# A change to a kernel

A Trainium2 kernel in raw Bass. Each change is traced through the code before it is run; then its result is given, and at the end why.

## The inputs

From the reference program:

~~~python
D_MODEL = 1024
BATCH = 1
SEQ = 256
DEPTH = 2
DEC_BATCH = 8
DEC_SEQ = 4
PAST_LEN = 2048
PAGE_SIZE = 128
CHUNK = 128
N_GROUPS_A = 8
D_A = 1024
GROUP_A = D_A // N_GROUPS_A
D_B = 1024
CONV_W = 3
D_PLE = 256
N_KEYS = 128
N_EXPERTS = N_KEYS * N_KEYS
PEER_HEADS = 8
D_QUERY = 256
D_HALF = D_QUERY // 2
TOPK = 16
PEER_BLOCK = 256
EPS = 1e-6
D_IN = 2 * D_A + 3 * D_B + 2 * D_MODEL
kernel_name = 'hybrid_gmlp_shortconv_peer_decoder_step'
_drawn_inputs = setup_inputs
def setup_inputs(seed: int = 0) -> dict:
    key = jax.random.key(seed)
    ks = jax.random.split(key, 32)
    f32 = jnp.float32
    nrm = lambda k, s, sc: (jax.random.normal(k, s, f32) * sc).astype(f32)
    gain = lambda k, s: 1.0 + 0.02 * jax.random.normal(k, s, f32)
    return {
        'x_prompt': nrm(ks[0], (BATCH, SEQ, D_MODEL), 1.0),
        'x_sample': nrm(ks[1], (DEC_BATCH, DEC_SEQ, D_MODEL), 1.0),
        'state_conv': nrm(ks[2], (DEPTH, DEC_BATCH, CONV_W - 1, D_B), 1.0),
        'p_prompt': nrm(ks[3], (DEPTH, BATCH, SEQ, D_PLE), 1.0),
        'p_sample': nrm(ks[4], (DEPTH, DEC_BATCH, DEC_SEQ, D_PLE), 1.0),
        'ln1': gain(ks[5], (DEPTH, D_MODEL)),
        'w_in': nrm(ks[6], (DEPTH, D_MODEL, D_IN), D_MODEL ** -0.5),
        'ln_v': gain(ks[7], (DEPTH, D_A)),
        'w_s': nrm(ks[8], (DEPTH, N_GROUPS_A, CHUNK, CHUNK), CHUNK ** -0.5),
        'b_s': gain(ks[9], (DEPTH, N_GROUPS_A, CHUNK)),
        'conv_w': nrm(ks[10], (DEPTH, CONV_W, D_B), CONV_W ** -0.5),
        'w_a': nrm(ks[11], (DEPTH, D_A, D_MODEL), D_A ** -0.5),
        'w_b': nrm(ks[12], (DEPTH, D_B, D_MODEL), D_B ** -0.5),
        'w_o': nrm(ks[13], (DEPTH, D_MODEL, D_MODEL), D_MODEL ** -0.5),
        'ln2': gain(ks[14], (DEPTH, D_MODEL)),
        'w_q': nrm(ks[15], (DEPTH, D_MODEL, PEER_HEADS * D_QUERY), D_MODEL ** -0.5),
        'k1': nrm(ks[16], (DEPTH, N_KEYS, D_HALF), D_HALF ** -0.5),
        'k2': nrm(ks[17], (DEPTH, N_KEYS, D_HALF), D_HALF ** -0.5),
        'u_tab': nrm(ks[18], (DEPTH, N_EXPERTS, D_MODEL), D_MODEL ** -0.5),
        'v_tab': nrm(ks[19], (DEPTH, N_EXPERTS, D_MODEL), PEER_HEADS ** -0.5),
        'ln3': gain(ks[20], (DEPTH, D_MODEL)),
        'w_pg': nrm(ks[21], (DEPTH, D_MODEL, D_MODEL), D_MODEL ** -0.5),
        'w_ple': nrm(ks[22], (DEPTH, D_PLE, D_MODEL), D_PLE ** -0.5),
        'ln_f': gain(ks[23], (D_MODEL,)),
    }
def setup_inputs(seed=0):
    import zlib
    import numpy as np
    out = dict(_drawn_inputs(seed))
    spreads = {}
    factors = {'ln3': 19.532, 'ln_f': 8.435}
    for name, (base, spread) in spreads.items():
        noise = np.random.default_rng([zlib.crc32(name.encode()), seed]).standard_normal(out[name].shape)
        drawn = base * np.exp(spread * noise) if base else spread * noise
        out[name] = __import__('jax').numpy.asarray(drawn.astype(out[name].dtype))
    for name, factor in factors.items():
        out[name] = (out[name] * factor).astype(out[name].dtype)
    return out
~~~

## The kernel

This version passes the check below. Parts that the changes do not touch are left out, as marked.

~~~python
import concourse.bass as bass
from concourse import mybir
from contextlib import ExitStack
P = 128
DEPTH = 2
D = 1024
C = D // P
SEQ, DEC_B, DEC_S = 256, 8, 4
DEC = DEC_B * DEC_S
T = SEQ + DEC
CHUNK = 128
GROUPS = 8
HEADS = 8
KEYS = 128
TOPK = 16
D_PLE = 256
CP = D_PLE // P
EPS = 1e-6
TT = 96
NT = T // TT
ROUTES = NT * HEADS
EXT = 2 + SEQ + DEC_B * (2 + DEC_S)
SEGS = ["v", "u", "c", "x", "b", "ga", "gb"]
Q_IN = 0
Q_A = 14
Q_B = 16
Q_O = 18
Q_Q = 20
Q_U = 24
Q_V = Q_U + KEYS // 4
Q_PG = Q_V + KEYS // 4
Q_PLE = Q_PG + 2
QUADS = Q_PLE + 1
UNITS = 4 * QUADS
U_TOP = 12
U_ONLY = 2
U_MIX = KEYS // 4 - U_TOP - U_ONLY
E_MIX = 4 * (U_TOP + U_ONLY)
EVACS = UNITS - KEYS
NORMS = 4
PREPS = 7
F32 = mybir.dt.float32
F32R = mybir.dt.float32r
U32 = mybir.dt.uint32
ALU = mybir.AluOpType
ACT = mybir.ActivationFunctionType
AX = mybir.AxisListType
LOWEST = -3.0e38
def hybrid_trunk(nc, stream, x_in, pe_in, conv_in, gains_in, ws_in, ws_blk_in, bias_in, keys_in,
                 y_out, conv_out, v_out):
    ctx = ExitStack()
    with ctx:
        def sb(name, shape, dt, where=ctx):
            return where.enter_context(nc.sbuf_tensor(name, shape, dt))
        def sem(name):
            return ctx.enter_context(nc.semaphore(name))
        raw = sb("raw", [P, 4, D], F32)
        w_hi = sb("w_hi", [P, 2, D], F32R)
        w_lo = sb("w_lo", [P, 2, D], F32R)
        h_hi = sb("h_hi", [P, C, T], F32R)
        h_lo = sb("h_lo", [P, C, T], F32R)
        gains = sb("gains", [P, DEPTH, 8, C], F32)
        iota = sb("iota", [P, P], F32)
        ident = sb("ident", [P, P], F32)
        ones = sb("ones", [P, P], F32)
        eps = sb("eps", [P, 1], F32)
        routeT = sb("routeT", [P, 3, T], F32)
        hot1 = sb("hot1", [P, 4, P], F32)
        hot2 = sb("hot2", [P, 4, P], F32)
        act_u = sb("act_u", [P, 2, T], F32)
# ... lines 71 to 84 left out
        after = sb("after", [P, C, 2 + 2 * DEC_B], F32, mixer)
        mixer.close()
        routing = ExitStack()
        scores = sb("scores", [TT, ROUTES, 2, KEYS], F32, routing)
        row = sb("row", [TT, 2, KEYS], F32, routing)
        top = sb("top", [TT, TOPK], F32, routing)
        cut = sb("cut", [TT, 2, KEYS], F32, routing)
        cand = sb("cand", [TT, TOPK, TOPK], F32, routing)
        cand2 = sb("cand2", [TT, TOPK, TOPK], F32, routing)
        hit = sb("hit", [TT, 2, TOPK, TOPK], F32, routing)
        best = sb("best", [TT, 2, TOPK], F32, routing)
        besti = sb("besti", [TT, 2, TOPK], U32, routing)
        bestf = sb("bestf", [TT, 2, TOPK], F32, routing)
        pick = sb("pick", [TT, TOPK], U32, routing)
        pick2 = sb("pick2", [TT, 2, TOPK], U32, routing)
        pickf = sb("pickf", [TT, 2, TOPK], F32, routing)
        route = sb("route", [TT, 3, ROUTES, TOPK], F32, routing)
        total = sb("total", [TT, ROUTES], F32, routing)
        keys = sb("keys", [P, 2, KEYS], F32, routing)
        routing.close()
        front.close()
        mat = sb("mat", [P, KEYS, T], F32)
        sq = ext[:, :, 0:T]
        ps = ctx.enter_context(nc.psum_tensor("ps", [P, 8, 512], F32))
        x_keep = nc.dram_tensor("x_keep", (P, C * T), F32, kind="Internal").ap()
        raw_in = [sem(f"raw_in{j}") for j in range(4)]
        hi = sem("hi")
        lo = sem("lo")
        mm = sem("mm")
        evac = sem("evac")
        passed = sem("passed")
# ... lines 116 to 134 left out
        mix_ok = sem("mix_ok")
# ... lines 136 to 140 left out
        s_used = sem("s_used")
# ... lines 142 to 146 left out
        ex_ok = sem("ex_ok")
        rt_w = sem("rt_w")
        rT_ok = sem("rT_ok")
        rT_in = sem("rT_in")
        one_ok = sem("one_ok")
        hot_ok = sem("hot_ok")
        g_ok = sem("g_ok")
        g_used = sem("g_used")
        au_used = sem("au_used")
        m_hi = sem("m_hi")
        m_lo = sem("m_lo")
        block = ctx.enter_context(nc.Block())
        def flat(ap):
            return ap.rearrange("p a b -> p (a b)")
        def sample(ap):
            return ap.rearrange("p c (b s) -> p c b s", b=DEC_B)
        def unit_ap(tensor, k):
            return tensor[:, bass.ds(k, 1), :].rearrange("p o n -> p (o n)")
        @block.sync
        def _(sp):
            quads = stream.rearrange("(q j) p n -> j q p n", j=4)
            for j in range(4):
                sp.dma_start(raw[:, j, :], quads[j, 0]).then_inc(raw_in[j], 16)
            with sp.Fori(1, DEPTH * QUADS) as q:
                free = [sp.snap(q * 4 + (j - 3)) for j in range(4)]
                for j in range(4):
                    src = quads[j][bass.ds(q, 1)].rearrange("o p n -> (o p) n")
                    sp.wait_ge(lo, free[j])
                    sp.dma_start(raw[:, j, :], src).then_inc(raw_in[j], 16)
        @block.gpsimd
        def _(pool):
            pool.dma_start(gains[:, :, :, :], gains_in).then_inc(gains_got, 16)
            pool.dma_start(x[:, :, :], x_in).then_inc(x_got, 16)
            pool.iota(iota[:, :], [[1, P]], base=0, channel_multiplier=0,
                      allow_small_or_imprecise_dtypes=True).then_inc(const_pool, 1)
            pool.wait_ge(const_dve, 3)
            pool.affine_select(ident[:, :], ident[:, :], [[-1, P]], ALU.is_equal, 0.0, base=0,
                               channel_multiplier=1).then_inc(const_pool, 1)
            with pool.Fori(0, DEPTH) as L:
# ... lines 186 to 189 left out
                pool.dma_start(ws[:, :, :], ws_in[bass.ds(L, 1)].rearrange("o p g t -> (o p) g t")
                               ).then_inc(mixw_got, 16)
                pool.dma_start(bias[:, :, :], bias_in[bass.ds(L, 1)]).then_inc(mixw_got, 16)
                pool.dma_start(prev[:, :, :, :].rearrange("p c b s -> p (c b s)"),
                               conv_in[bass.ds(L, 1)].rearrange("o p c b s -> (o p) (c b s)")
# ... lines 195 to 211 left out
                pool.sem_inc(passed, 1)
                pool.dma_start(conv_out[bass.ds(L, 1)].rearrange("o p c s -> (o p) (c s)"),
                               flat(after[:, :, :])).then_inc(out_c, 16)
                pool.wait_ge(s_used, L * GROUPS + GROUPS)
                pool.sem_inc(passed, 1)
                pool.dma_start(keys[:, :, :], keys_in[bass.ds(L, 1)].rearrange("o p h k -> (o p) h k")
                               ).then_inc(keys_got, 16)
                pool.wait_ge(x_new, L * 3 + 2)
                pool.sem_inc(passed, 1)
                pool.dma_start(x_keep, flat(x[:, :, :])).then_inc(kept, 16)
                pool.wait_ge(rT_in, L + 1)
                pool.sem_inc(passed, 1)
                pool.memset(mat[:, E_MIX:KEYS, :], 1.0).then_inc(one_ok, 1)
                pool.wait_ge(m_lo, L * KEYS + KEYS)
                pool.sem_inc(passed, 1)
                pool.dma_start(flat(x[:, :, :]), x_keep).then_inc(back, 16)
                pool.dma_start(z[:, 0:CP, :], pe_in[bass.ds(L, 1)].rearrange("o p c t -> (o p) c t")
                               ).then_inc(pe_got, 16)
# ... lines 230 to 236 left out
        def _(act):
            for _ in range(4):
                act.nop().then_inc(evac, 1)
            act.wait_ge(const_dve, 3)
            act.wait_ge(x_got, 16)
            with act.Fori(0, DEPTH) as L:
                q0 = act.snap(L * QUADS)
                u0 = act.snap(L * UNITS)
                def split(q, j):
                    act.wait_ge(raw_in[j], (q0 + q) * 16 + 16)
                    act.activation(w_hi[:, j % 2, :], raw[:, j, :], ACT.Copy).then_inc(hi, 1)
                def step(q, j, last=False):
                    act.wait_ge(mm, u0 + q * 4 + (j + 1))
                    if not last:
                        split(q + (j + 2) // 4, (j + 2) % 4)
                def segment(q_first, quads, evacuate):
                    with act.Fori(0, quads) as i:
                        for j in range(4):
                            step(i + q_first, j)
                            evacuate(i, j).then_inc(evac, 1)
                def squares(n, src):
                    act.activation(sq, src, ACT.Square).then_inc(sq_ok, 1)
                def mean_root(n):
                    act.wait_ge(ss_ok, L * NORMS + n)
                    act.activation(root[:, :], ps[:, 4, 0:T], ACT.Sqrt, bias=eps[:, 0:1],
                                   scale=1.0 / D).then_inc(rt_ok, 1)
                def upper(dst, src):
                    act.activation(dst, src, ACT.Copy).then_inc(op_hi, 1)
                def to_z(first, func):
                    def evacuate(i, j):
                        return act.activation(unit_ap(z, i * 4 + (first + j)), ps[:, j, 0:T], func)
                    return evacuate
# ... lines 269 to 296 left out
                segment(Q_B, 2, to_z(16, ACT.Copy))
                act.wait_ge(mix_ok, L + 1)
                upper(h_hi[:, :, :], t_op[:, :, :])
                segment(Q_O, 2, to_z(24, ACT.Copy))
# ... lines 301 to 307 left out
                for g in range(ROUTES // 2):
                    act.wait_ge(sc_ok, L * (ROUTES // 2) + (g + 1))
                    act.activation(scores[:, 2 * g:2 * g + 2, :, :].rearrange("p a b k -> p (a b k)"),
                                   ps[0:TT, 4 + g % 4, :], ACT.Copy).then_inc(sc_in, 1)
                def to_mat(i, j):
                    return act.activation(unit_ap(mat, i * 4 + j), ps[:, j, 0:T], ACT.Gelu_apprx_tanh)
                act.wait_ge(kept, L * 16 + 16)
                segment(Q_U, U_TOP, to_mat)
                act.wait_ge(top_ok, L + 1)
                act.activation(route[:, 2, :, :].rearrange("p r k -> p (r k)"),
                               route[:, 2, :, :].rearrange("p r k -> p (r k)"), ACT.Exp).then_inc(ex_ok, 1)
                def to_mat2(i, j):
                    return act.activation(unit_ap(mat, i * 4 + (4 * U_TOP + j)), ps[:, j, 0:T],
                                          ACT.Gelu_apprx_tanh)
                segment(Q_U + U_TOP, U_ONLY, to_mat2)
                with act.Fori(0, U_MIX) as i:
                    for j in range(4):
                        step(i + (Q_U + U_TOP + U_ONLY), j)
                        act.wait_ge(au_used, L * (4 * U_MIX) + i * 4 + (j + 1))
                        act.activation(act_u[:, j % 2, :], ps[:, j, 0:T], ACT.Gelu_apprx_tanh).then_inc(evac, 1)
                def mat_upper(e, j):
                    act.activation(h_hi[:, j, :], unit_ap(mat, e), ACT.Copy).then_inc(m_hi, 1)
                act.wait_ge(au_used, L * (4 * U_MIX) + (4 * U_MIX + 2))
                act.wait_ge(g_used, L * (T // 4) + (T // 4 + 2))
                mat_upper(0, 0)
                mat_upper(1, 1)
                with act.Fori(0, KEYS // 4 - 1) as i:
# ... lines 335 to 349 left out
                for j in range(4):
                    step(Q_PLE, j, last=(j >= 2))
                    for k in range(2):
                        a = act.activation(z[:, 16 + 2 * j + k, :], ps[:, (2 * j + k) % 4, 0:T], ACT.Copy)
                    a.then_inc(evac, 1)
            act.wait_ge(x_new, DEPTH * 3 + 1)
            act.activation(sq, x[:, :, :], ACT.Square).then_inc(sq_ok, 1)
            act.wait_ge(ss_ok, DEPTH * NORMS + 1)
            act.activation(root[:, :], ps[:, 4, 0:T], ACT.Sqrt, bias=eps[:, 0:1], scale=1.0 / D).then_inc(rt_ok, 1)
        @block.vector
        def _(dve):
            dve.memset(ones[:, :], 1.0).then_inc(const_dve, 1)
            dve.memset(ident[:, :], 1.0).then_inc(const_dve, 1)
            dve.memset(eps[:, :], EPS).then_inc(const_dve, 1)
            for _ in range(2):
# ... lines 365 to 370 left out
            def norm(gain_of, n, src):
                dve.wait_ge(rt_ok, n)
                dve.reciprocal(root[:, :], root[:, :])
                dve.drain()
                for c in range(C):
                    t = dve.scalar_tensor_tensor(out=t_op[:, c, :], in0=src[:, c, :], scalar=gain_of(c),
                                                 in1=root[:, :], op0=ALU.mult, op1=ALU.mult)
                t.then_inc(nt_ok, 1)
                dve.drain()
            with dve.Fori(0, DEPTH) as L:
                u0 = dve.snap(L * UNITS)
                def split(q, j):
                    dve.wait_ge(hi, u0 + q * 4 + (j + 1))
                    dve.tensor_tensor(w_lo[:, j % 2, :], raw[:, j, :], w_hi[:, j % 2, :].bitcast(F32),
                                      ALU.subtract).then_inc(lo, 1)
                def ahead(q, j):
                    split(q + (j + 2) // 4, (j + 2) % 4)
                def segment(q_first, quads):
                    dve.sem_inc(passed, 1)
                    with dve.Fori(0, quads) as i:
                        for j in range(4):
                            ahead(i + q_first, j)
                def gain(kind):
                    return lambda c: gains[:, bass.ds(L, 1), kind, c:c + 1].rearrange("p o c -> p (o c)")
                def evacuated(quads):
                    dve.wait_ge(evac, L * EVACS + (4 + 4 * quads))
                def lower(n, dst, src, upper_half):
                    dve.wait_ge(op_hi, L * PREPS + n)
                    dve.tensor_tensor(dst, src, upper_half.bitcast(F32), ALU.subtract).then_inc(op_lo, 1)
# ... lines 400 to 425 left out
                N = EXT - 2
# ... lines 427 to 438 left out
                dve.tensor_tensor(sample(z[:, 32:40, SEQ:T]), sample(z[:, 32:40, SEQ:T]),
                                  sample(tap[:, :, 2 + SEQ:EXT])[:, :, :, 0:DEC_S], ALU.mult).then_inc(ab_ok, 1)
                dve.drain()
                segment(11, 3)
# ... lines 443 to 451 left out
                dve.wait_ge(out_v, L * 16 + 16)
                dve.tensor_tensor(t_op[:, :, :], z[:, 0:8, :], z[:, 16:24, :], ALU.add).then_inc(mix_ok, 1)
                lower(4, h_lo[:, :, :], t_op[:, :, :], h_hi[:, :, :])
                segment(Q_O, 2)
                evacuated(Q_O + 2)
                dve.tensor_tensor(x[:, :, :], x[:, :, :], z[:, 24:32, :], ALU.add).then_inc(x_new, 1)
                dve.drain()
                norm(gain(2), L * NORMS + 3, x)
                lower(5, h_lo[:, :, :], t_op[:, :, :], h_hi[:, :, :])
                segment(Q_Q, 4)
                def top16(dst, idx, src, spare):
                    dve.max(dst[:, 0:8], src)
                    dve.drain()
                    dve.max_index(idx[:, 0:8], dst[:, 0:8], src)
                    dve.match_replace(spare, dst[:, 0:8], src, LOWEST)
                    dve.drain()
                    dve.max(dst[:, 8:16], spare)
                    dve.drain()
                    dve.max_index(idx[:, 8:16], dst[:, 8:16], spare)
                def choose(r):
                    dve.tensor_copy(row[:, :, :], scores[:, bass.ds(r, 1), :, :].rearrange("p o h k -> p (o h) k"))
                    dve.drain()
                    for half in range(2):
                        top16(best[:, half, :], besti[:, half, :], row[:, half, :], cut[:, half, :])
                    dve.drain()
                    dve.tensor_copy(bestf[:, :, :], besti[:, :, :])
                    dve.tensor_tensor(cand[:, :, :], best[:, 0, :].unsqueeze(2).to_broadcast([TT, TOPK, TOPK]),
                                      best[:, 1, :].unsqueeze(1).to_broadcast([TT, TOPK, TOPK]), ALU.add)
                    dve.drain()
                    top16(top[:, :], pick[:, :], flat(cand[:, :, :]), flat(cand2[:, :, :]))
                    dve.drain()
                    dve.tensor_scalar(pick2[:, 0, :], pick[:, :], 4, None, ALU.logical_shift_right)
                    dve.tensor_scalar(pick2[:, 1, :], pick[:, :], 15, None, ALU.bitwise_and)
                    dve.drain()
                    dve.tensor_copy(pickf[:, :, :], pick2[:, :, :])
                    dve.drain()
                    for half in range(2):
                        dve.tensor_tensor(hit[:, half, :, :],
                                          pickf[:, half, :].unsqueeze(2).to_broadcast([TT, TOPK, TOPK]),
                                          iota[0:TT, 0:TOPK].unsqueeze(1).to_broadcast([TT, TOPK, TOPK]), ALU.is_equal)
                    dve.drain()
                    for half in range(2):
                        dve.tensor_tensor(hit[:, half, :, :], hit[:, half, :, :],
                                          bestf[:, half, :].unsqueeze(1).to_broadcast([TT, TOPK, TOPK]), ALU.mult)
                    dve.drain()
                    dve.tensor_reduce(route[:, 0:2, bass.ds(r, 1), :].rearrange("p h o k -> p h (o k)"),
                                      hit[:, :, :, :], AX.X, ALU.add)
                    dve.tensor_scalar(route[:, 2, bass.ds(r, 1), :].rearrange("p o k -> p (o k)"), top[:, :],
                                      top[:, 0:1], None, ALU.subtract)
                dve.wait_ge(sc_in, L * (ROUTES // 2) + ROUTES // 2)
                dve.sem_inc(passed, 1)
                with dve.Fori(0, U_TOP) as i:
                    for j in range(4):
                        ahead(i + Q_U, j)
                        if j % 2 == 1:
                            choose(i * 2 + j // 2)
                dve.drain().then_inc(top_ok, 1)
                segment(Q_U + U_TOP, 1)
                dve.wait_ge(ex_ok, L + 1)
                dve.tensor_reduce(total[:, :], route[:, 2, :, :], AX.X, ALU.add)
                dve.drain()
                dve.reciprocal(total[:, :], total[:, :])
                dve.drain()
                dve.tensor_tensor(route[:, 2, :, :], route[:, 2, :, :],
                                  total[:, :].unsqueeze(2).to_broadcast([TT, ROUTES, TOPK]), ALU.mult)
                dve.drain().then_inc(rt_w, 1)
                segment(Q_U + U_TOP + 1, U_ONLY - 1)
                dve.wait_ge(rT_ok, L + 1)
                for k in range(3):
                    dve.tensor_copy(routeT[:, k, :], ps[:, 4 + k, 0:T])
                dve.drain().then_inc(rT_in, 1)
                def one_hots(g):
                    for k in range(4):
                        def col(a):
                            return routeT[:, a, bass.ds(g * 4 + k, 1)]
                        dve.tensor_scalar(hot1[:, k, :], iota[:, :], col(0), col(2), ALU.is_equal, ALU.mult)
                        dve.tensor_scalar(hot2[:, k, :], iota[:, :], col(1), None, ALU.is_equal)
                    dve.drain().then_inc(hot_ok, 1)
                dve.wait_ge(one_ok, L + 1)
                dve.sem_inc(passed, 1)
                with dve.Fori(0, U_MIX) as i:
                    for j in range(4):
                        g = i * 4 + j
                        one_hots(g)
                        ahead(i + (Q_U + U_TOP + U_ONLY), j)
                        dve.wait_ge(evac, L * EVACS + g + (4 * (Q_U + U_TOP + U_ONLY) + 5))
                        tile = unit_ap(mat, i * 4 + (E_MIX + j))
                        dve.tensor_tensor(tile, tile, act_u[:, j % 2, :], ALU.mult).then_inc(au_used, 1)
                        dve.drain()
                        dve.wait_ge(g_ok, L * (T // 4) + g + 1)
                        part = mat[:, :, bass.ds(g * 4, 4)]
                        dve.tensor_tensor(part, part, ps[:, 4 + j % 2, :].rearrange("p (k e) -> p e k", k=4),
                                          ALU.mult).then_inc(g_used, 1)
                        dve.drain()
                def mat_lower(e, j):
                    dve.wait_ge(m_hi, L * KEYS + e + 1)
                    dve.tensor_tensor(h_lo[:, j, :], unit_ap(mat, e), h_hi[:, j, :].bitcast(F32),
                                      ALU.subtract).then_inc(m_lo, 1)
                mat_lower(0, 0)
                mat_lower(1, 1)
                with dve.Fori(0, KEYS // 4 - 1) as i:
                    for j in range(4):
                        ahead(i + Q_V, j)
                        mat_lower(i * 4 + (j + 2), (j + 2) % 4)
                for j in range(4):
                    ahead(Q_PG - 1, j)
                    if j < 2:
                        mat_lower(KEYS - 2 + j, j + 2)
                dve.wait_ge(mm, u0 + 4 * Q_PG)
                dve.wait_ge(back, L * 16 + 16)
                for c in range(C):
# ... lines 563 to 572 left out
                dve.drain()
                dve.tensor_tensor(x[:, :, :], x[:, :, :], z[:, 16:24, :], ALU.add).then_inc(x_new, 1)
                dve.drain()
            norm(lambda c: gains[:, 0, 7, c:c + 1], DEPTH * NORMS + 1, x)
        @block.tensor
        def _(pe):
            pe.wait_ge(const_dve, 3)
            pe.wait_ge(const_pool, 2)
            def sum_squares(n):
                pe.wait_ge(sq_ok, n)
                for c in range(C):
                    m = pe.matmul(ps[:, 4, 0:T], ones[:, :], sq[:, c, :], start=(c == 0), stop=(c == C - 1))
                m.then_inc(ss_ok, 1)
            with pe.Fori(0, DEPTH) as L:
                u0 = pe.snap(L * UNITS)
                e0 = pe.snap(L * EVACS)
                def product(out, w, j, col, rhs_hi, rhs_lo, first, last):
                    wh = w_hi[:, j % 2, col:col + P]
                    wl = w_lo[:, j % 2, col:col + P]
                    pe.matmul(out, wh, rhs_hi, start=first, stop=False)
                    pe.matmul(out, wh, rhs_lo, start=False, stop=False)
                    return pe.matmul(out, wl, rhs_hi, start=False, stop=last)
                def unit(q, j, evac_q, a_hi, a_lo):
                    pe.wait_ge(lo, u0 + q * 4 + (j + 1))
                    pe.wait_ge(evac, e0 + evac_q * 4 + (j + 1))
                    for c in range(C):
                        m = product(ps[:, j, 0:T], None, j, c * P, a_hi[:, c, :], a_lo[:, c, :], c == 0, c == C - 1)
                    m.then_inc(mm, 1)
                def segment(q_first, quads, a_hi=h_hi, a_lo=h_lo, skipped=0):
                    pe.sem_inc(passed, 1)
                    with pe.Fori(0, quads) as i:
                        for j in range(4):
                            unit(i + q_first, j, i + (q_first - skipped), a_hi, a_lo)
                def operand(n):
                    pe.wait_ge(op_lo, L * PREPS + n)
# ... lines 608 to 624 left out
                for g in range(GROUPS):
                    if g >= 4:
                        pe.wait_ge(s_used, L * GROUPS + (g - 3))
                    out = ps[:, 4 + g % 4, 0:T]
                    pe.matmul(out, ones[0:1, :], bias[0:1, g, :], start=True, stop=False)
# ... lines 630 to 632 left out
                    pe.matmul(out[:, SEQ:T], v_tok[0:DEC, 2, g * P:g * P + P], ws_blk[:, g, :],
                              start=False, stop=True).then_inc(s_ok, 1)
                segment(8, 6)
                operand(2)
# ... lines 637 to 644 left out
                pe.wait_ge(keys_got, L * 16 + 16)
                pe.wait_ge(evac, e0 + (4 + 4 * (Q_Q + 4)))
                for r in range(ROUTES):
                    g, tile, head = r // 2, r // HEADS, r % HEADS
                    if r % 2 == 0 and g >= 4:
                        pe.wait_ge(sc_in, L * (ROUTES // 2) + (g - 3))
                    for half in range(2):
                        at = r % 2 * 2 * KEYS + half * KEYS
# ... lines 653 to 659 left out
                for k in range(3):
                    for tile in range(NT):
                        m = pe.transpose(ps[:, 4 + k, tile * TT:tile * TT + TT],
                                         route[:, k, tile * HEADS:tile * HEADS + HEADS, :].rearrange(
                                             "p r k -> p (r k)"), ident[0:TT, 0:TT])
                m.then_inc(rT_ok, 1)
                with pe.Fori(0, U_MIX) as i:
                    for j in range(4):
                        q = i + (Q_U + U_TOP + U_ONLY)
                        unit(q, j, q, h_hi, h_lo)
                        pe.wait_ge(hot_ok, L * (T // 4) + i * 4 + (j + 1))
                        pe.wait_ge(g_used, L * (T // 4) + i * 4 + (j + 1))
                        for k in range(4):
                            m = pe.matmul(ps[:, 4 + j % 2, k * P:k * P + P], hot2[:, k, :], hot1[:, k, :],
                                          start=True, stop=True)
                        m.then_inc(g_ok, 1)
                def expert_unit(q, j, e, first=False, last=False):
                    pe.wait_ge(lo, u0 + q * 4 + (j + 1))
                    pe.wait_ge(m_lo, L * KEYS + e + 1)
                    for c in range(C):
                        m = product(ps[:, c, 0:T], None, j, c * P, h_hi[:, j, :], h_lo[:, j, :], first, last)
                    m.then_inc(mm, 1)
                for j in range(4):
                    expert_unit(Q_V, j, j, first=(j == 0))
# ... lines 684 to 692 left out
                for j in range(4):
                    pe.wait_ge(lo, u0 + (4 * Q_PLE + j + 1))
                    pe.wait_ge(evac, e0 + (4 * (Q_PLE - KEYS // 4) + j + 3))
                    for k in range(2):
                        for c in range(CP):
                            m = product(ps[:, (2 * j + k) % 4, 0:T], None, j, (k * CP + c) * P,
                                        b_hi[:, c, :], b_lo[:, c, :], c == 0, c == CP - 1)
                    m.then_inc(mm, 1)
            sum_squares(DEPTH * NORMS + 1)
def kernel(x_prompt, x_sample, state_conv, p_prompt, p_sample, ln1, w_in, ln_v, w_s, b_s, conv_w, w_a, w_b,
# ... lines 703 to 706 left out
    def lay(a):
        return np.ascontiguousarray(np.asarray(a))
    def tiles(w):
        w = np.asarray(w)
        k, n = w.shape
        return w.reshape(k // P, P, n // P, P).transpose(2, 1, 0, 3).reshape(n // P, P, k)
# ... lines 713 to 732 left out
    def tokens(prompt, sample):
        f = prompt.shape[-1]
        a = np.concatenate([np.asarray(prompt).reshape(SEQ, f), np.asarray(sample).reshape(DEC, f)])
        return lay(a.T.reshape(f // P, P, T).transpose(1, 0, 2))
    def per_feature(a):
        return np.asarray(a).reshape(C, P).T
# ... lines 739 to 745 left out
    keys = np.stack([np.asarray(k1).transpose(0, 2, 1), np.asarray(k2).transpose(0, 2, 1)], axis=2)
# ... lines 747 to 759 left out
    ins = [nc.dram_tensor(n, a.shape, F32, kind="ExternalInput").ap() for n, a in arrays.items()]
    shapes = {"y_out": (P, C, T), "conv_out": (DEPTH, P, C, 2 + 2 * DEC_B),
              "v_out": (DEPTH, P, C, DEC)}
    outs = [nc.dram_tensor(n, sh, F32, kind="ExternalOutput").ap() for n, sh in shapes.items()]
# ... lines 764 to 766 left out
    after = got["conv_out"]
# ... lines 768 to 772 left out
~~~

## The check

Each version is built for the chip and then run in the instruction-level simulator with its race detector on. The run must end, and the outputs must be finite and agree with the reference within bounds. A version can fail by a data race, a semaphore race, a deadlock, NaN or inf, wrong values, a read of memory that it has not written, or a refusal by the build. The simulator fills memory that was never written with NaN and refuses most reads of bytes that still belong to an earlier tile. The race detector takes semaphore waits and drains, with what follows from them, as order. Queue order serves between TensorE's matmuls and transposes, except in the row-tile case below; on another engine it does not order a compute instruction's write after an earlier compute instruction's read, whatever the distance. It also counts as data races, when nothing orders them, two engines on one PSUM bank and 32-partition quadrant, reads included; two matmuls from different row tiles of one tiling mode into one bank and quadrant; and two Pool instructions in which different Q7 cores both read or both write the same 16 partitions, the cores being counted from each operand's start partition. A wait on an engine's compute instruction covers its earlier compute instructions. Most reads of SBUF or PSUM bytes last written under another tensor's name are refused, padding included.

## Change 1, to the kernel above

~~~diff
--- before.py
+++ after.py
@@ -32,9 +32,12 @@
 Q_PLE = Q_PG + 2
 QUADS = Q_PLE + 1
 UNITS = 4 * QUADS
-U_TOP = 12
-U_ONLY = 2
-U_MIX = KEYS // 4 - U_TOP - U_ONLY
+U_MIX = 12
+GROUP = 4
+N_GROUPS = T // GROUP
+PER_QUAD = N_GROUPS // U_MIX
+U_ONLY = 3
+U_TOP = KEYS // 4 - U_ONLY - U_MIX
 E_MIX = 4 * (U_TOP + U_ONLY)
 EVACS = UNITS - KEYS
 NORMS = 4
@@ -86,25 +89,25 @@
         mixer.close()
         routing = ExitStack()
         scores = sb("scores", [TT, ROUTES, 2, KEYS], F32, routing)
-        row = sb("row", [TT, 2, KEYS], F32, routing)
-        top = sb("top", [TT, TOPK], F32, routing)
-        cut = sb("cut", [TT, 2, KEYS], F32, routing)
-        cand = sb("cand", [TT, TOPK, TOPK], F32, routing)
-        cand2 = sb("cand2", [TT, TOPK, TOPK], F32, routing)
-        hit = sb("hit", [TT, 2, TOPK, TOPK], F32, routing)
-        best = sb("best", [TT, 2, TOPK], F32, routing)
-        besti = sb("besti", [TT, 2, TOPK], U32, routing)
-        bestf = sb("bestf", [TT, 2, TOPK], F32, routing)
-        pick = sb("pick", [TT, TOPK], U32, routing)
-        pick2 = sb("pick2", [TT, 2, TOPK], U32, routing)
-        pickf = sb("pickf", [TT, 2, TOPK], F32, routing)
+        row = sb("row", [TT, 4, KEYS], F32, routing)
+        best = sb("best", [TT, 4, TOPK], F32, routing)
+        besti = sb("besti", [TT, 4, TOPK], U32, routing)
+        bestf = sb("bestf", [TT, 4, TOPK], F32, routing)
+        hit = sb("hit", [TT, 4, TOPK, TOPK], F32, routing)
+        top = sb("top", [TT, 2, TOPK], F32, routing)
+        pick = sb("pick", [TT, 2, TOPK], U32, routing)
+        pick2 = sb("pick2", [TT, 4, TOPK], U32, routing)
+        pickf = sb("pickf", [TT, 4, TOPK], F32, routing)
         route = sb("route", [TT, 3, ROUTES, TOPK], F32, routing)
         total = sb("total", [TT, ROUTES], F32, routing)
-        keys = sb("keys", [P, 2, KEYS], F32, routing)
         routing.close()
         front.close()
         mat = sb("mat", [P, KEYS, T], F32)
         sq = ext[:, :, 0:T]
+        keys = z[:, 5 * C, 0:2 * KEYS].rearrange("p (h k) -> p h k", h=2)
+        cut = hit[:, 0:2, :, :].rearrange("p r (h a) b -> p (r h) (a b)", h=2)
+        cand = hit[:, 2:4, :, :]
+        cand2 = row[:, :, :].rearrange("p (r h) (a b) -> p r (h a) b", r=2, b=TOPK)
         ps = ctx.enter_context(nc.psum_tensor("ps", [P, 8, 512], F32))
         x_keep = nc.dram_tensor("x_keep", (P, C * T), F32, kind="Internal").ap()
         raw_in = [sem(f"raw_in{j}") for j in range(4)]
@@ -148,7 +151,6 @@
         rt_w = sem("rt_w")
         rT_ok = sem("rT_ok")
         rT_in = sem("rT_in")
-        one_ok = sem("one_ok")
         hot_ok = sem("hot_ok")
         g_ok = sem("g_ok")
         g_used = sem("g_used")
@@ -212,16 +214,22 @@
                 pool.sem_inc(passed, 1)
                 pool.dma_start(conv_out[bass.ds(L, 1)].rearrange("o p c s -> (o p) (c s)"),
                                flat(after[:, :, :])).then_inc(out_c, 16)
-                pool.wait_ge(s_used, L * GROUPS + GROUPS)
+                pool.wait_ge(mix_ok, L + 1)
                 pool.sem_inc(passed, 1)
                 pool.dma_start(keys[:, :, :], keys_in[bass.ds(L, 1)].rearrange("o p h k -> (o p) h k")
                                ).then_inc(keys_got, 16)
                 pool.wait_ge(x_new, L * 3 + 2)
                 pool.sem_inc(passed, 1)
                 pool.dma_start(x_keep, flat(x[:, :, :])).then_inc(kept, 16)
-                pool.wait_ge(rT_in, L + 1)
+                pool.wait_ge(lo, L * UNITS + 4 * Q_U + 2)
                 pool.sem_inc(passed, 1)
-                pool.memset(mat[:, E_MIX:KEYS, :], 1.0).then_inc(one_ok, 1)
+                with pool.Fori(Q_U, Q_V) as q:
+                    for j in range(4):
+                        n = q * 4 + (j + 2)
+                        pool.wait_ge(hi, L * UNITS + n + 1)
+                        pool.sem_inc(passed, 1)
+                        pool.tensor_tensor(w_lo[:, j % 2, :], raw[:, (j + 2) % 4, :],
+                                           w_hi[:, j % 2, :].bitcast(F32), ALU.subtract).then_inc(lo, 1)
                 pool.wait_ge(m_lo, L * KEYS + KEYS)
                 pool.sem_inc(passed, 1)
                 pool.dma_start(flat(x[:, :, :]), x_keep).then_inc(back, 16)
@@ -314,8 +322,7 @@
                 act.wait_ge(kept, L * 16 + 16)
                 segment(Q_U, U_TOP, to_mat)
                 act.wait_ge(top_ok, L + 1)
-                act.activation(route[:, 2, :, :].rearrange("p r k -> p (r k)"),
-                               route[:, 2, :, :].rearrange("p r k -> p (r k)"), ACT.Exp).then_inc(ex_ok, 1)
+                act.activation(route[:, 2, :, :], route[:, 2, :, :], ACT.Exp).then_inc(ex_ok, 1)
                 def to_mat2(i, j):
                     return act.activation(unit_ap(mat, i * 4 + (4 * U_TOP + j)), ps[:, j, 0:T],
                                           ACT.Gelu_apprx_tanh)
@@ -328,7 +335,7 @@
                 def mat_upper(e, j):
                     act.activation(h_hi[:, j, :], unit_ap(mat, e), ACT.Copy).then_inc(m_hi, 1)
                 act.wait_ge(au_used, L * (4 * U_MIX) + (4 * U_MIX + 2))
-                act.wait_ge(g_used, L * (T // 4) + (T // 4 + 2))
+                act.wait_ge(g_used, L * N_GROUPS + (N_GROUPS + 2))
                 mat_upper(0, 0)
                 mat_upper(1, 1)
                 with act.Fori(0, KEYS // 4 - 1) as i:
@@ -459,54 +466,60 @@
                 norm(gain(2), L * NORMS + 3, x)
                 lower(5, h_lo[:, :, :], t_op[:, :, :], h_hi[:, :, :])
                 segment(Q_Q, 4)
-                def top16(dst, idx, src, spare):
-                    dve.max(dst[:, 0:8], src)
-                    dve.drain()
-                    dve.max_index(idx[:, 0:8], dst[:, 0:8], src)
-                    dve.match_replace(spare, dst[:, 0:8], src, LOWEST)
-                    dve.drain()
-                    dve.max(dst[:, 8:16], spare)
-                    dve.drain()
-                    dve.max_index(idx[:, 8:16], dst[:, 8:16], spare)
-                def choose(r):
-                    dve.tensor_copy(row[:, :, :], scores[:, bass.ds(r, 1), :, :].rearrange("p o h k -> p (o h) k"))
-                    dve.drain()
-                    for half in range(2):
-                        top16(best[:, half, :], besti[:, half, :], row[:, half, :], cut[:, half, :])
-                    dve.drain()
+                def top16(pairs):
+                    for dst, idx, src, spare in pairs:
+                        dve.max(dst[:, 0:8], src)
+                    dve.drain()
+                    for dst, idx, src, spare in pairs:
+                        dve.match_replace(spare, dst[:, 0:8], src, LOWEST)
+                        dve.max_index(idx[:, 0:8], dst[:, 0:8], src)
+                    dve.drain()
+                    for dst, idx, src, spare in pairs:
+                        dve.max(dst[:, 8:16], spare)
+                    dve.drain()
+                    for dst, idx, src, spare in pairs:
+                        dve.max_index(idx[:, 8:16], dst[:, 8:16], spare)
+                    dve.drain()
+                def choose(pair):
+                    grid = [TT, 2, TOPK, TOPK]
+                    dve.tensor_copy(row[:, :, :].rearrange("p h k -> p (h k)"),
+                                    scores[:, bass.ds(pair * 2, 2), :, :].rearrange("p r h k -> p (r h k)"))
+                    dve.drain()
+                    top16([(best[:, h, :], besti[:, h, :], row[:, h, :], cut[:, h, :]) for h in range(4)])
                     dve.tensor_copy(bestf[:, :, :], besti[:, :, :])
-                    dve.tensor_tensor(cand[:, :, :], best[:, 0, :].unsqueeze(2).to_broadcast([TT, TOPK, TOPK]),
-                                      best[:, 1, :].unsqueeze(1).to_broadcast([TT, TOPK, TOPK]), ALU.add)
-                    dve.drain()
-                    top16(top[:, :], pick[:, :], flat(cand[:, :, :]), flat(cand2[:, :, :]))
-                    dve.drain()
-                    dve.tensor_scalar(pick2[:, 0, :], pick[:, :], 4, None, ALU.logical_shift_right)
-                    dve.tensor_scalar(pick2[:, 1, :], pick[:, :], 15, None, ALU.bitwise_and)
+                    by_route = best[:, :, :].rearrange("p (r h) k -> p r h k", h=2)
+                    dve.tensor_tensor(cand[:, :, :, :], by_route[:, :, 0, :].unsqueeze(3).to_broadcast(grid),
+                                      by_route[:, :, 1, :].unsqueeze(2).to_broadcast(grid), ALU.add)
+                    dve.drain()
+                    top16([(top[:, r, :], pick[:, r, :], flat(cand[:, r, :, :]), flat(cand2[:, r, :, :]))
+                           for r in range(2)])
+                    ranks = pick2[:, :, :].rearrange("p (r h) k -> p r h k", h=2)
+                    dve.tensor_scalar(ranks[:, :, 0, :], pick[:, :, :], 4, None, ALU.logical_shift_right)
+                    dve.tensor_scalar(ranks[:, :, 1, :], pick[:, :, :], 15, None, ALU.bitwise_and)
                     dve.drain()
                     dve.tensor_copy(pickf[:, :, :], pick2[:, :, :])
-                    dve.drain()
-                    for half in range(2):
-                        dve.tensor_tensor(hit[:, half, :, :],
-                                          pickf[:, half, :].unsqueeze(2).to_broadcast([TT, TOPK, TOPK]),
-                                          iota[0:TT, 0:TOPK].unsqueeze(1).to_broadcast([TT, TOPK, TOPK]), ALU.is_equal)
-                    dve.drain()
-                    for half in range(2):
-                        dve.tensor_tensor(hit[:, half, :, :], hit[:, half, :, :],
-                                          bestf[:, half, :].unsqueeze(1).to_broadcast([TT, TOPK, TOPK]), ALU.mult)
-                    dve.drain()
-                    dve.tensor_reduce(route[:, 0:2, bass.ds(r, 1), :].rearrange("p h o k -> p h (o k)"),
-                                      hit[:, :, :, :], AX.X, ALU.add)
-                    dve.tensor_scalar(route[:, 2, bass.ds(r, 1), :].rearrange("p o k -> p (o k)"), top[:, :],
-                                      top[:, 0:1], None, ALU.subtract)
+                    for r in range(2):
+                        dve.tensor_scalar(route[:, 2, bass.ds(pair * 2 + r, 1), :].rearrange("p o k -> p (o k)"),
+                                          top[:, r, :], top[:, r, 0:1], None, ALU.subtract)
+                    dve.drain()
+                    grid = [TT, 4, TOPK, TOPK]
+                    dve.tensor_tensor(hit[:, :, :, :], pickf[:, :, :].unsqueeze(3).to_broadcast(grid),
+                                      iota[0:TT, 0:TOPK].unsqueeze(1).unsqueeze(1).to_broadcast(grid),
+                                      ALU.is_equal)
+                    dve.drain()
+                    dve.tensor_tensor(hit[:, :, :, :], hit[:, :, :, :],
+                                      bestf[:, :, :].unsqueeze(2).to_broadcast(grid), ALU.mult)
+                    dve.drain()
+                    for r in range(2):
+                        dve.tensor_reduce(route[:, 0:2, bass.ds(pair * 2 + r, 1), :].rearrange(
+                            "p h o k -> p h (o k)"), hit[:, 2 * r:2 * r + 2, :, :], AX.X, ALU.add)
                 dve.wait_ge(sc_in, L * (ROUTES // 2) + ROUTES // 2)
                 dve.sem_inc(passed, 1)
-                with dve.Fori(0, U_TOP) as i:
-                    for j in range(4):
-                        ahead(i + Q_U, j)
-                        if j % 2 == 1:
-                            choose(i * 2 + j // 2)
+                with dve.Fori(0, ROUTES // 2) as pair:
+                    choose(pair)
                 dve.drain().then_inc(top_ok, 1)
-                segment(Q_U + U_TOP, 1)
+                before = KEYS - -(-4 * (3 * TOPK + 1) * ROUTES // (4 * T)) - 1
+                dve.memset(mat[:, E_MIX:before, :], 1.0)
                 dve.wait_ge(ex_ok, L + 1)
                 dve.tensor_reduce(total[:, :], route[:, 2, :, :], AX.X, ALU.add)
                 dve.drain()
@@ -515,40 +528,53 @@
                 dve.tensor_tensor(route[:, 2, :, :], route[:, 2, :, :],
                                   total[:, :].unsqueeze(2).to_broadcast([TT, ROUTES, TOPK]), ALU.mult)
                 dve.drain().then_inc(rt_w, 1)
-                segment(Q_U + U_TOP + 1, U_ONLY - 1)
                 dve.wait_ge(rT_ok, L + 1)
                 for k in range(3):
                     dve.tensor_copy(routeT[:, k, :], ps[:, 4 + k, 0:T])
                 dve.drain().then_inc(rT_in, 1)
                 def one_hots(g):
-                    for k in range(4):
-                        def col(a):
-                            return routeT[:, a, bass.ds(g * 4 + k, 1)]
-                        dve.tensor_scalar(hot1[:, k, :], iota[:, :], col(0), col(2), ALU.is_equal, ALU.mult)
-                        dve.tensor_scalar(hot2[:, k, :], iota[:, :], col(1), None, ALU.is_equal)
-                    dve.drain().then_inc(hot_ok, 1)
-                dve.wait_ge(one_ok, L + 1)
-                dve.sem_inc(passed, 1)
-                with dve.Fori(0, U_MIX) as i:
-                    for j in range(4):
-                        g = i * 4 + j
-                        one_hots(g)
-                        ahead(i + (Q_U + U_TOP + U_ONLY), j)
-                        dve.wait_ge(evac, L * EVACS + g + (4 * (Q_U + U_TOP + U_ONLY) + 5))
-                        tile = unit_ap(mat, i * 4 + (E_MIX + j))
-                        dve.tensor_tensor(tile, tile, act_u[:, j % 2, :], ALU.mult).then_inc(au_used, 1)
-                        dve.drain()
-                        dve.wait_ge(g_ok, L * (T // 4) + g + 1)
-                        part = mat[:, :, bass.ds(g * 4, 4)]
-                        dve.tensor_tensor(part, part, ps[:, 4 + j % 2, :].rearrange("p (k e) -> p e k", k=4),
+                    for k in range(GROUP):
+                        dve.tensor_scalar(hot1[:, k, :], iota[:, :], routeT[:, 0, bass.ds(g * GROUP + k, 1)],
+                                          routeT[:, 2, bass.ds(g * GROUP + k, 1)], ALU.is_equal, ALU.mult)
+                    grid = [P, GROUP, P]
+                    dve.tensor_tensor(hot2[:, :, :], iota[:, :].unsqueeze(1).to_broadcast(grid),
+                                      routeT[:, 1, bass.ds(g * GROUP, GROUP)].unsqueeze(2).to_broadcast(grid),
+                                      ALU.is_equal).then_inc(hot_ok, 1)
+                def spread(i, last=False):
+                    tile_after = {1: 0, 3: 1, 4: 2, 5: 3}
+                    tiles = 0
+                    for k in range(PER_QUAD):
+                        g = i * PER_QUAD + k
+                        dve.wait_ge(g_ok, L * N_GROUPS + g + 1)
+                        if not (last and k == PER_QUAD - 1):
+                            one_hots(g + 1)
+                        dve.wait_ge(au_used, L * (4 * U_MIX) + i * 4 + (tiles + 2))
+                        part = mat[:, :, bass.ds(g * GROUP, GROUP)]
+                        dve.tensor_tensor(part, part, ps[:, 4 + k % 2, :].rearrange("p (k e) -> p e k", k=GROUP),
                                           ALU.mult).then_inc(g_used, 1)
-                        dve.drain()
+                        if k in tile_after:
+                            j = tile_after[k]
+                            dve.wait_ge(evac, L * EVACS + i * 4 + (4 * (Q_U + U_TOP + U_ONLY) + 5 + j))
+                            dve.wait_ge(g_used, L * N_GROUPS + g + 3)
+                            tile = unit_ap(mat, i * 4 + (E_MIX + j))
+                            dve.tensor_tensor(tile, tile, act_u[:, j % 2, :], ALU.mult).then_inc(au_used, 1)
+                            tiles += 1
+                dve.memset(mat[:, before:KEYS, :], 1.0)
+                evacuated(Q_U + U_TOP + U_ONLY)
+                one_hots(0)
+                dve.drain()
+                with dve.Fori(0, U_MIX - 1) as i:
+                    spread(i)
+                spread(U_MIX - 1, last=True)
+                dve.drain()
                 def mat_lower(e, j):
                     dve.wait_ge(m_hi, L * KEYS + e + 1)
                     dve.tensor_tensor(h_lo[:, j, :], unit_ap(mat, e), h_hi[:, j, :].bitcast(F32),
                                       ALU.subtract).then_inc(m_lo, 1)
                 mat_lower(0, 0)
                 mat_lower(1, 1)
+                dve.wait_ge(lo, u0 + 4 * Q_V + 2)
+                dve.sem_inc(passed, 1)
                 with dve.Fori(0, KEYS // 4 - 1) as i:
                     for j in range(4):
                         ahead(i + Q_V, j)
@@ -586,7 +612,7 @@
             with pe.Fori(0, DEPTH) as L:
                 u0 = pe.snap(L * UNITS)
                 e0 = pe.snap(L * EVACS)
-                def product(out, w, j, col, rhs_hi, rhs_lo, first, last):
+                def product(out, j, col, rhs_hi, rhs_lo, first, last):
                     wh = w_hi[:, j % 2, col:col + P]
                     wl = w_lo[:, j % 2, col:col + P]
                     pe.matmul(out, wh, rhs_hi, start=first, stop=False)
@@ -596,7 +622,7 @@
                     pe.wait_ge(lo, u0 + q * 4 + (j + 1))
                     pe.wait_ge(evac, e0 + evac_q * 4 + (j + 1))
                     for c in range(C):
-                        m = product(ps[:, j, 0:T], None, j, c * P, a_hi[:, c, :], a_lo[:, c, :], c == 0, c == C - 1)
+                        m = product(ps[:, j, 0:T], j, c * P, a_hi[:, c, :], a_lo[:, c, :], c == 0, c == C - 1)
                     m.then_inc(mm, 1)
                 def segment(q_first, quads, a_hi=h_hi, a_lo=h_lo, skipped=0):
                     pe.sem_inc(passed, 1)
@@ -660,24 +686,33 @@
                 for k in range(3):
                     for tile in range(NT):
                         m = pe.transpose(ps[:, 4 + k, tile * TT:tile * TT + TT],
-                                         route[:, k, tile * HEADS:tile * HEADS + HEADS, :].rearrange(
-                                             "p r k -> p (r k)"), ident[0:TT, 0:TT])
+                                         route[:, k, tile * HEADS:tile * HEADS + HEADS, :].rearrange("p r k -> p (r k)"),
+                                         ident[0:TT, 0:TT])
                 m.then_inc(rT_ok, 1)
                 with pe.Fori(0, U_MIX) as i:
+                    groups_at = [5, 10, 16, 21, 26, 31]
+                    done, k = 0, 0
                     for j in range(4):
-                        q = i + (Q_U + U_TOP + U_ONLY)
-                        unit(q, j, q, h_hi, h_lo)
-                        pe.wait_ge(hot_ok, L * (T // 4) + i * 4 + (j + 1))
-                        pe.wait_ge(g_used, L * (T // 4) + i * 4 + (j + 1))
-                        for k in range(4):
-                            m = pe.matmul(ps[:, 4 + j % 2, k * P:k * P + P], hot2[:, k, :], hot1[:, k, :],
-                                          start=True, stop=True)
-                        m.then_inc(g_ok, 1)
+                        pe.wait_ge(lo, u0 + i * 4 + (4 * (Q_U + U_TOP + U_ONLY) + j + 1))
+                        pe.wait_ge(evac, e0 + i * 4 + (4 * (Q_U + U_TOP + U_ONLY) + j + 1))
+                        for c in range(C):
+                            m = product(ps[:, j, 0:T], j, c * P, h_hi[:, c, :], h_lo[:, c, :], c == 0, c == C - 1)
+                            if c == C - 1:
+                                m.then_inc(mm, 1)
+                            done += 1
+                            if done in groups_at:
+                                pe.wait_ge(hot_ok, L * N_GROUPS + i * PER_QUAD + (k + 1))
+                                pe.wait_ge(g_used, L * N_GROUPS + i * PER_QUAD + (k + 1))
+                                for t in range(GROUP):
+                                    m = pe.matmul(ps[:, 4 + k % 2, t * P:t * P + P], hot2[:, t, :], hot1[:, t, :],
+                                                  start=True, stop=True)
+                                m.then_inc(g_ok, 1)
+                                k += 1
                 def expert_unit(q, j, e, first=False, last=False):
                     pe.wait_ge(lo, u0 + q * 4 + (j + 1))
                     pe.wait_ge(m_lo, L * KEYS + e + 1)
                     for c in range(C):
-                        m = product(ps[:, c, 0:T], None, j, c * P, h_hi[:, j, :], h_lo[:, j, :], first, last)
+                        m = product(ps[:, c, 0:T], j, c * P, h_hi[:, j, :], h_lo[:, j, :], first, last)
                     m.then_inc(mm, 1)
                 for j in range(4):
                     expert_unit(Q_V, j, j, first=(j == 0))
@@ -695,7 +730,7 @@
                     pe.wait_ge(evac, e0 + (4 * (Q_PLE - KEYS // 4) + j + 3))
                     for k in range(2):
                         for c in range(CP):
-                            m = product(ps[:, (2 * j + k) % 4, 0:T], None, j, (k * CP + c) * P,
+                            m = product(ps[:, (2 * j + k) % 4, 0:T], j, (k * CP + c) * P,
                                         b_hi[:, c, :], b_lo[:, c, :], c == 0, c == CP - 1)
                     m.then_inc(mm, 1)
             sum_squares(DEPTH * NORMS + 1)
~~~

### Trace

1. The hunks, in order.
 - Constants: `U_MIX` 12, `GROUP` 4, `N_GROUPS` 72, `PER_QUAD` 6, `U_ONLY` 3, `U_TOP` 17, `E_MIX` 80.
 - Routing buffers: the scratch handles a pair of routes. `cut` and `cand` view `hit`, `cand2` views `row`, and `keys` views z plane 40.
 - `one_ok` is gone.
 - Pool: keys DMA waits `mix_ok`; the memset is replaced by 128 subtractions that increment `lo`.
 - ScalarE: Exp drops its flattening `rearrange`; the `g_used` constant is renamed.
 - VectorE: new `top16`/`choose`, two memsets of `mat`, `spread` with semaphore waits in place of drains, and a wait on `lo`.
 - TensorE: `product` loses an argument, and six one-hot groups are placed inside each quad.

2. Who increments `lo`, and can the counts mix? VectorE's `segment(Q_Q, 4)` ends at q=23, j=3, unit 97, so `lo` = base+98. Pool waits `L * UNITS + 4 * Q_U + 2` = base+98, then handles n = 98 (q=24, j=0) to n = 225 (q=55, j=3), ending at base+226. VectorE waits `u0 + 4 * Q_V + 2` = base+226 before `ahead(Q_V, 0)`, unit 226. Each handover waits for the full previous count, so no wait can be met by a different engine's increment.

3. Does Pool overwrite `w_lo` while TensorE reads it? For unit n, Pool waits `hi` at n+1. ScalarE makes that increment after `mm` reached n-1, meaning unit n-2 finished. `raw[:, (j + 2) % 4]` and `w_hi[:, j % 2]` fit n=98: slots 2 and 0. ScalarE's rewrite of `w_hi` follows `mm`, which follows `lo`, hence Pool's read. All operands are in SBUF, and each Q7 core keeps to its own partitions. Closed.

4. `keys` at z plane 40, elements 0:256 of 288, is in bounds if z holds the seven segments. Plane 40 is gate `ga`. The DMA waits `mix_ok`, whose addition comes after VectorE's gate use. `to_z(24)` writes planes 24 to 31. The query planes are in left-out lines and are not guessed. ScalarE overwrites the bytes through `mat` only after every `sc_ok`, which covers TensorE's reads of keys.

5. Space. Old scratch sums to 37216 bytes: scores 24576, row/cut/cand/cand2 4096, hit 2048, top/pick 128, best/besti/bestf 384, pick2/pickf 256, route 4608, total 96, keys 1024. New: 24576+2048+768+4096+256+512+4608+96 = 36960. The stack shrinks by 256 bytes. `mat` is unchanged.

6. Hazards inside `choose`. Pair 0: `row` gets 512 values and a drain follows. `max`, drain, then `match_replace` writes `cut` (`hit[0:2]`); the previous pair's reduce of `hit` lies behind two drains. `max_index` reads the same source without writing it. After `top16`'s last drain, `cand` goes to `hit[2:4]`. `cand2` goes to `row` after drains behind the last row read. The full `hit` is written after the drains behind the last reads of `cut` and `cand`. `top` is read for route, then a drain precedes its next write. Pair 11 reads scores 22 and 23. The views keep the tensor's own name, and every byte is written before it is read.

7. Values and shapes. `cand[r, a, b]` has flat index 16a+b, so shift 4 and mask 15 give the ranks; `ranks[:, r, h]` is row 2r+h, matching `bestf`. The products need three free dimensions, which the existing `sample(...)` `tensor_tensor` also has with unmergeable steps. Reducing `hit[2r:2r+2]` gives both indices.

8. Does the early memset destroy route? `before`: 4*49*24 = 4704; 4704/1152 rounds up to 5; 128-5-1 = 122. Planes 80 to 121 are set before Exp finishes, planes 122 to 127 later. This is safe if route and total lie at or after byte 140544 of `mat`. The front sizes are partly left out (kernel). They follow 32256 bytes of scratch, so routing must begin at 108288 or later. x 9216, z 64512, t_op 9216, ext 9792 and two more operands of 9216 would give 111168, consistent with this but not proved. With that start, ScalarE's planes 0 to 67 (78336 bytes) also miss scores. The second memset follows `rT_ok` and the drain, so route's reads are over.

9. Initial state of `mat`. `evacuated(44)` waits 4+176 = 180, so planes 0 to 79 are written. The memsets cover 80 to 127, and a drain follows `one_hots(0)`. The first part product reads complete data.

10. One-hots. `one_hots(g + 1)` writes `hot1`/`hot2` only after `g_ok` reaches g+1, so TensorE has read group g. TensorE waits `hot_ok` at g+1, and the increment on the last instruction covers the earlier ones. Calls per layer: 1+71 = 72, index at most 284:288. `g_used`, by the final `+ 2`, starts at 2; group g waits g+1, meaning part g-2 is done, the same bank. First use of bank 4 follows the `routeT` copies through `hot_ok`.

11. Are tile and part products ordered without drains? Quad 0: k=0 waits `au_used` 2. After k=1's part, tile 0 waits `g_used` g+3 = 4: both parts finished. k=2 waits `au_used` 3, so tile 0 is complete. Tiles 1, 2, 3 follow k=3, 4, 5, with `g_used` 6, 7, 8. Quad 6 starts at g=36 and waits `au_used` 26. The last tile waits 74, and ScalarE waits `au_used` 50 and `g_used` 74. Successive parts touch disjoint tokens. `evac` waits 181+j, exactly unit 176+j. Closed by the self-waits.

12. Can this cycle deadlock? Groups come at products 5, 10, 16, 21, 26, 31 of 32. Tile 0 needs unit 0, before group 1. Tile 1 needs unit 1, before group 3; tile 2 needs unit 2, before group 4. Tile 3 needs unit 3, whose final product has no wait. ScalarE's unit 2 needs tile 0, unit 3 tile 1, next quad's unit 0 tile 2: each is reachable. ScalarE splits n+2 before its `au_used` wait. Earlier, `choose` needs only scores, so `top_ok` arrives independently.

13. PSUM: units use banks 0 to 3 and groups alternate banks 4 and 5, so VectorE reads one while TensorE fills the other. As the Trainium skill's PSUM page states, `first_mm` clears has_written bits only in its own bank, so interleaved groups do not disturb a unit's sum in another bank. At product 16, `mm` is attached before `m` is reassigned.

14. Weighing: no printed line yields a fault. The riskiest access is `dve.memset(mat[:, E_MIX:before, :], 1.0)` beside Exp on route, held apart by `before` = 122 if the front is as large as step 8 needs. Among ordering risks, tile against part is closed by `dve.wait_ge(g_used, L * N_GROUPS + g + 3)` and the `au_used` wait. The forecast is a pass, with layout the remaining doubt.

Verdict before the run: it passes the check (chance of passing: 84 in 100).

### Result

The version passed the check.

## Why change 1 passed

A near version failed with a data race:

~~~text
RaceCondition: Single-core race (core 0)
READ(mat) without proper synchronization with prior op WRITE(mat) which is Activation instruction #382, but this READ is only synchronized with Activation instructions through #381.
Prior Instruction I-1479 : ACT Activation out=[dt.float32@mat_set:R[Activation_tmp_1477][[36864, 128], [1, 288]]] in=[dt.float32@ps_set+1024:[[4096, 128], [1, 288]], 0, 1, 0] func=ActivationFunctionType.Gelu_apprx_tanh  update:S[evac]++1
[cut]
~~~

From that version to this one:

~~~diff
--- before.py
+++ after.py
@@ -561,4 +561,5 @@
                             tiles += 1
                 dve.memset(mat[:, before:KEYS, :], 1.0)
+                evacuated(Q_U + U_TOP + U_ONLY)
                 one_hots(0)
                 dve.drain()
~~~

The weakest point is the first part product of `spread`. It reads `mat[:, :, bass.ds(g * GROUP, GROUP)]`, so all 128 planes, of which ScalarE writes 0 to 79. `evacuated(Q_U + U_TOP + U_ONLY)` waits for `evac` 4 + 4*44 = 180 in layer 0, hence for unit 175 and plane 79.

Without that line, the reader has `g_ok`. TensorE's group 0 comes inside unit 176, after `evac` 177, which covers evacuations only through unit 172. Its `lo` wait, at 177, reaches further: Pool waited for the `hi` of unit 176, which ScalarE issues in the step of unit 174, just before evacuating 174. Everything through that split is ordered; planes 78 and 79 are not.

The message fits: a Gelu write to `mat`, Activation #382, with order only through #381. Its source `ps_set+1024` is bank 2, so j = 2, likely unit 174 and plane 78. The near version differs only by the missing line.

The kernel before the change waited for `evac` at `g + (4 * (Q_U + U_TOP + U_ONLY) + 5)` before every part product. `spread` moves that wait behind the second part. The deciding rule comes from the stated check: semaphore waits and what follows from them are order, and a wait on an engine's compute instruction covers its earlier compute instructions. The race on a chip was not run.

The trace in hindsight. The forecast was right. Step 9 decided it: `evacuated(44)` waits 180, so planes 0 to 79 are complete before the first part product. It named the line, though not the gap that would open without it, planes 78 and 79. Step 11 closed the tile and part hazards with the self-waits. Step 8 rested on buffer sizes partly left out. The passing run settles for the simulator that the first memset, of planes 80 to 121, does not damage route, and step 4's doubt about `keys` in plane 40 of z.

To carry over. When a consumer's semaphore wait is moved behind its first wide read of a buffer, count how far the remaining chain orders the producer, through every semaphore on it, and check that the last writes of the earlier phase are covered.
